# A change to a kernel

A Trainium2 kernel in raw Bass. Each change is traced through the code before it is run; then its result is given, and at the end why.

## The inputs

From the reference program:

~~~python
D_MODEL = 1024
BATCH = 1
SEQ = 1024
DEPTH = 1
DEC_BATCH = 1
DEC_SEQ = 256
PAST_LEN = 128
GRID_W = 64
CHUNK = 128
A_GROUPS = 4
A_WIDTH = 512
A_GC = A_WIDTH // A_GROUPS
POOL_WINDOWS = (2, 4, 8, 16)
B_WIDTH = 512
B_GC = B_WIDTH // len(POOL_WINDOWS)
N_HEADS = 8
N_KV_HEADS = 2
HEAD_DIM = 64
C_WIDTH = N_HEADS * HEAD_DIM
KV_WIDTH = N_KV_HEADS * HEAD_DIM
Q_BLOCK = 128
ROPE_THETA = 10000.0
ROPE_PAIRS_AXIS = HEAD_DIM // 4
D_WIDTH = 512
CONV_W = 3
N_BRANCHES = 4
A_COLS = 2 * A_WIDTH
B_COLS = B_WIDTH
C_COLS = C_WIDTH + 2 * KV_WIDTH
D_COLS = 3 * D_WIDTH
G_COLS = N_BRANCHES * D_MODEL
OFF_A = 0
OFF_B = OFF_A + A_COLS
OFF_C = OFF_B + B_COLS
OFF_D = OFF_C + C_COLS
OFF_G = OFF_D + D_COLS
N_IN = OFF_G + G_COLS
N_EXPERTS = 16
D_FF_EXPERT = 1024
EC_CAPACITY = 2
ALPHA = (2 * DEPTH) ** 0.25
BETA = (8 * DEPTH) ** -0.25
LN_EPS = 1e-5
RMS_EPS = 1e-6
kernel_name = 'hybrid_bidir_encoder_two_groups'
_drawn_inputs = setup_inputs
def setup_inputs(seed: int = 0) -> dict:
    key = jax.random.key(seed)
    ks = iter(jax.random.split(key, 40))
    def nrm(shape, scale):
        return jax.random.normal(next(ks), shape, jnp.float32) * scale
    L, D, E, F = DEPTH, D_MODEL, N_EXPERTS, D_FF_EXPERT
    return {
        'x_prompt': nrm((BATCH, SEQ, D), 1.0),
        'x_sample': nrm((DEC_BATCH, DEC_SEQ, D), 1.0),
        'c_prompt': nrm((BATCH, D), 1.0),
        'c_sample': nrm((DEC_BATCH, D), 1.0),
        'w_ada': nrm((L, D, 6 * D), 0.5 * D ** -0.5),
        'b_ada': nrm((L, 6 * D), 0.02),
        'w_in': nrm((L, D, N_IN), D ** -0.5),
        'a_ln_g': 1.0 + nrm((L, A_WIDTH), 0.02),
        'a_ln_b': nrm((L, A_WIDTH), 0.02),
        'a_ws': nrm((L, A_GROUPS, CHUNK, CHUNK), CHUNK ** -0.5),
        'a_bs': 1.0 + nrm((L, A_GROUPS, CHUNK), 0.02),
        'b_wg': nrm((L, len(POOL_WINDOWS), B_GC, B_GC), B_GC ** -0.5),
        'b_scale': 1.0 + nrm((L, B_WIDTH), 0.02),
        'c_q_g': 1.0 + nrm((L, HEAD_DIM), 0.02),
        'c_k_g': 1.0 + nrm((L, HEAD_DIM), 0.02),
        'd_conv': nrm((L, CONV_W, D_WIDTH), CONV_W ** -0.5),
        'p_a': nrm((L, A_WIDTH, D), A_WIDTH ** -0.5),
        'p_b': nrm((L, B_WIDTH, D), B_WIDTH ** -0.5),
        'p_c': nrm((L, C_WIDTH, D), C_WIDTH ** -0.5),
        'p_d': nrm((L, D_WIDTH, D), D_WIDTH ** -0.5),
        'w_o': nrm((L, D, D), BETA * D ** -0.5),
        'ln1_g': 1.0 + nrm((L, D), 0.02),
        'ln1_b': nrm((L, D), 0.02),
        'r_w': nrm((L, D, E), D ** -0.5),
        'r_b': nrm((L, E), 0.01),
        'e_w1': nrm((L, E, D, F), D ** -0.5),
        'e_w3': nrm((L, E, D, F), D ** -0.5),
        'e_w2': nrm((L, E, F, D), BETA * F ** -0.5),
        'ln2_g': 1.0 + nrm((L, D), 0.02),
        'ln2_b': nrm((L, D), 0.02),
    }
def setup_inputs(seed=0):
    import zlib
    import numpy as np
    out = dict(_drawn_inputs(seed))
    spreads = {}
    factors = {'b_ada': 4.297,
     'a_ln_g': 64.0,
     'a_ln_b': 64.0,
     'a_bs': 60.763,
     'b_scale': 50.0,
     'c_q_g': 48.327,
     'c_k_g': 48.604,
     'ln1_g': 7.636,
     'ln1_b': 7.703,
     'r_b': 64.0,
     'ln2_g': 7.608,
     'ln2_b': 8.024,
     'r_w': 4.212,
     'e_w1': 4.263,
     'e_w3': 3.973,
     'e_w2': 3.961}
    for name, (base, spread) in spreads.items():
        noise = np.random.default_rng([zlib.crc32(name.encode()), seed]).standard_normal(out[name].shape)
        drawn = base * np.exp(spread * noise) if base else spread * noise
        out[name] = __import__('jax').numpy.asarray(drawn.astype(out[name].dtype))
    for name, factor in factors.items():
        out[name] = (out[name] * factor).astype(out[name].dtype)
    return out
~~~

## The kernel

This version passes the check below. Parts that the changes do not touch are left out, as marked.

~~~python
import itertools
from contextlib import ExitStack
import numpy as np
import concourse.bass as bass
from concourse import mybir
F32 = mybir.dt.float32
U32 = mybir.dt.uint32
ALU = mybir.AluOpType
ACT = mybir.ActivationFunctionType
AX = mybir.AxisListType
ds = bass.ds
P = 128
T_PROMPT, T_SAMPLE = 1024, 256
# ... lines 14 to 17 left out
D = 1024
KD = D // P
W_BR = 512
KB = W_BR // P
# ... lines 22 to 29 left out
NE = 16
CAP_P, CAP_S = 2 * T_PROMPT // NE, 2 * T_SAMPLE // NE
CAP = CAP_P + CAP_S
# ... lines 33 to 40 left out
class Chain:
    def __init__(self, eng, sem):
        self.eng, self.sem, self.n, self.base = eng, sem, 0, 0
    def did(self, instruction):
        instruction.then_inc(self.sem, 1)
        self.n += 1
    def settle(self):
        self.eng.wait_ge(self.sem, self.base + self.n)
    def enter(self, i, per_turn):
        self.before, self.per = self.n, per_turn
        self.base, self.n = self.before + i * per_turn, 0
# ... lines 52 to 54 left out
def build(nc, x, c, w_ada, b_ada, w_in, a_ln_g, a_ln_b, a_ws, a_bs, b_wg, b_scale, c_q_g, c_k_g,
          d_conv, p_all, w_o, ln1_g, ln1_b, r_w, r_b, e_w1, e_w3, e_w2, ln2_g, ln2_b,
          rope, inv_count, out):
    with ExitStack() as ctx:
        def sb(name, shape, dt=F32):
            return ctx.enter_context(nc.sbuf_tensor(name, shape, dt))
        def sem(name):
            return ctx.enter_context(nc.semaphore(name))
        def sems(names):
            return [sem(name) for name in names.split()]
# ... lines 65 to 85 left out
        RQ = sb("RQ", [P, 8960])
        RV = sb("RV", [P, 5120])
        RY = sb("RY", [P, 5120])
        RW = sb("RW", [P, 3072])
        RT = sb("RT", [P, 7040])
        RC = sb("RC", [P, 2048])
# ... lines 92 to 120 left out
        PS = ctx.enter_context(nc.psum_tensor("PS", [P, 8, 512], F32))
# ... lines 122 to 138 left out
        HT, KH = T // 2, KD // 2
# ... lines 140 to 148 left out
        s2, s3, s4 = (RT[:, 4288 + 512 * i:4800 + 512 * i].rearrange("p (k n) -> p k n", k=KH) for i in range(3))
# ... lines 150 to 168 left out
        sums, inverse = small[:, 32:36], small[:, 36:40]
# ... lines 170 to 193 left out
        PT, ST = T_PROMPT // P, T_SAMPLE // P
# ... lines 195 to 200 left out
        affT = RT[0:TK, 0:HALF]
# ... lines 202 to 204 left out
        lpart_ps, lpart_sb = PS[:, 6, 128:256], RT[:, 5120:5248]
# ... lines 206 to 208 left out
        top_v, top_f = RT[0:TK, 512:640], RT[0:TK, 640:768]
        top_i = sb("top_i", [TK, CAP_P], U32)
        top_ranks = RT[:, 768:960].rearrange("p (a n) -> p a n", a=2)
        first_wins, index_gap = RT[:, 960:960 + NE], RT[:, 976:976 + NE]
        idx_p, idx_s = sb("idx_p", [P, NE], U32), sb("idx_s", [CAP_S, NE], U32)
        gate_p, gate_s = sb("gate_p", [P, NE]), sb("gate_s", [P, NE])
        get_idx_p, get_idx_s = sb("get_idx_p", [P, 1], U32), sb("get_idx_s", [CAP_S, 1], U32)
        add_idx_p, add_idx_s = sb("add_idx_p", [P, 1], U32), sb("add_idx_s", [P, 1], U32)
        QW = D // 4
# ... lines 218 to 220 left out
        w_half = [RV[:, 0:4096].rearrange("p (k n) -> p k n", k=KD)]
        w_half += [R1[:, 4096 * c:4096 * c + 4096].rearrange("p (k n) -> p k n", k=KD) for c in (4, 3, 2, 1, 0)]
        xg_p, xg_s = RQ[:, 0:D], RQ[0:CAP_S, D:2 * D]
        xgT, gT = (RQ[:, 2048 + 1280 * i:3328 + 1280 * i].rearrange("p (k n) -> p k n", k=KD) for i in range(2))
        g2_p, g2_s = RQ[:, 4608:4608 + D], RQ[:, 5632:5632 + QW]
        out_p, out_s = RQ[:, 5888:6912], RQ[:, 6912:6912 + QW]
        silu = [RQ[:, 7168 + CAP * s:7168 + CAP * (s + 1)] for s in range(2)]
        xt_p = PS[:, 0:2, :].rearrange("p a (b n) -> p (a b) n", n=P)
        xt_s = PS[:, 2, 0:KD * CAP_S].rearrange("p (k n) -> p k n", k=KD)
# ... lines 230 to 235 stand in the diff
        ln2g_b, ln2b_b = row(RY, 0), row(RY, 1)
        y_in = [row(RT, 1 + i) for i in range(5)] + [row(RW, i) for i in range(3)] + [row(RC, i) for i in range(ST)]
        chosen_in, y_spent = row(RY, 2), [row(RY, 3), row(RY, 4)]
        Y_LOADS = ((0,), (1,), (2, 3), (4, 5), (6, 7), (8, 9))
        nth_last = lambda i: i if i < PT else i + 1
        mod2_by_feature, mod2_rows_turned = sems("mod2_by_feature mod2_rows_turned")
        mod2_rows_copied, mod2_rows_stored = sems("mod2_rows_copied mod2_rows_stored")
        row_constants_in, w_o_in, x1_scaled = sems("row_constants_in w_o_in x1_scaled")
        sample_rows_in, router_w_in = sems("sample_rows_in router_w_in")
        y_row_stored, h2_row_stored = [sem("y_row_stored0"), sem("y_row_stored1")], [sem("h2_row_stored0"), sem("h2_row_stored1")]
        merged_tile_taken, w_o_product_done, y_gated, x_added = sems("merged_tile_taken w_o_product_done y_gated x_added")
        var2_ready, rstd2_ready, x1_ready, h2_ready = sems("var2_ready rstd2_ready x1_ready h2_ready")
        h2_turned, h2T_copied, logits_done, logit_max_ready = sems("h2_turned h2T_copied logits_done logit_max_ready")
        route_exp_done, affinity_ready, affinity_turned = sems("route_exp_done affinity_ready affinity_turned")
        affinity_copied = sem("affinity_copied")
        top_found, top_turned, top_copied, ramp_and_half2_reversed = sems("top_found top_turned top_copied ramp_and_half2_reversed")
        choice_ready, sample_choice_ready, sample_y_kept = sems("choice_ready sample_choice_ready sample_y_kept")
        sample_ab_done, sample_silu_done, sample_g_ready = sems("sample_ab_done sample_silu_done sample_g_ready")
        sample_g_turned, sample_gT_ready = sems("sample_g_turned sample_gT_ready")
        affT_filled, router_zeroed, logit_parts_done = sems("affT_filled router_zeroed logit_parts_done")
# ... lines 256 to 269 stand in the diff
        pair_weights_in, p_tiles_in = [sem("pair_weights_in0"), sem("pair_weights_in1")], sem("p_tiles_in")
        weight_sums_ready, token_sums_ready = sems("weight_sums_ready token_sums_ready")
        p_sums_ready, y_sums_ready = sems("p_sums_ready y_sums_ready")
        block_done, block_used, gate_ready, merge_added, conv_taken, conv_done = sems("block_done block_used gate_ready merge_added conv_taken conv_done")
        spatial_done, spatial_used, ya_ready = sems("spatial_done spatial_used ya_ready")
        pooled_by_pool, pooled_by_dve = sems("pooled_by_pool pooled_by_dve")
        branch_constants_in = sem("branch_constants_in")
        scores_done, score_max_ready, exp_done = sems("scores_done score_max_ready exp_done")
        inverse_ready, scaled_by_pool, scaled_by_act, prob_turned = sems("inverse_ready scaled_by_pool scaled_by_act prob_turned")
        probT_by_act, probT_by_dve, weighted_done, y_c_ready = sems("probT_by_act probT_by_dve weighted_done y_c_ready")
# ... lines 280 to 283 left out
        def gate_pairs(branch):
            return [Pair("gate", (COL_G + branch * D + 256 * i, COL_G + branch * D + 256 * i + P), 2 * i, branch, i) for i in range(4)]
# ... lines 286 to 301 left out
        def next_block(banks):
            bank = min(range(banks), key=lambda i: last_in_bank[i])
# ... lines 304 to 308 left out
        P_USE = ("p11", "p21", "p22", "p12")
# ... lines 310 to 341 left out
        setup_rows_in, silu_c_done, setup_rows_turned = sems("setup_rows_in silu_c_done setup_rows_turned")
        columns_ready = sem("columns_ready")
        w_ada_in = [sem(f"w_ada_in{m}") for m in range(4)]
        mod_ready_to_multiply, mod_parts_done = sems("mod_ready_to_multiply mod_parts_done")
        mod_parts_copied = sem("mod_parts_copied")
        mod_summed, mod_ready = sems("mod_summed mod_ready")
# ... lines 348 to 350 left out
        ws_in_sem, ws_turned = sems("ws_in_sem ws_turned")
        x_tile_in = [sem("x_tile_in0"), sem("x_tile_in1")]
        var_ready, rstd_ready, xh_ready, xh_turned = sems("var_ready rstd_ready xh_ready xh_turned")
        h_tile_ready, h_joined = sems("h_tile_ready h_joined")
        z1_done, z2_done, z3_done, z_copied, v_gelu_ready = sems("z1_done z2_done z3_done z_copied v_gelu_ready")
        qk_rotated, v_normed, v_ready, qk_turned, qk_copied = sems("qk_rotated v_normed v_ready qk_turned qk_copied")
        vector_own, pool_own = sems("vector_own pool_own")
        block = ctx.enter_context(nc.Block())
# ... lines 359 to 388 left out
        def _(sp):
# ... lines 390 to 460 left out
            sp.dma_start(wo_first, w_o[0:D - P, :].rearrange("(k p) n -> p k n", p=P)).then_inc(w_o_in, 16)
            sp.dma_start(wo_last, w_o[D - P:D, :]).then_inc(w_o_in, 16)
# ... lines 463 to 472 left out
            everywhere(sh2_b[1], mod_rows[1, D:2 * D]).then_inc(sample_rows_in, 16)
            everywhere(sc2_b[1], mod_rows[1, 2 * D:3 * D]).then_inc(sample_rows_in, 16)
# ... lines 475 to 481 left out
            def rows_turn(i, more, between=None):
                for s in range(2):
                    t = 2 * i + s
                    at = sp.snap(256 * i + P * s) if not isinstance(i, int) else 256 * i + P * s
                    if more:
                        sp.wait_ge(x_added, t + 1)
                        sp.dma_start(x_row[s], x[ds(at + 256, P), :]).then_inc(x_tile_in[s], 16)
                    sp.wait_ge(x1_scaled, t + 1)
                    sp.dma_start(y_rows[ds(at, P), :], xa_row[s]).then_inc(y_row_stored[s], 16)
# ... lines 491 to 494 left out
                    sp.dma_start(h2_rows[ds(at, P), :], h2_row[s]).then_inc(h2_row_stored[s], 16)
            HALVES = ((e_w1, 0), (e_w3, 0), (e_w1, 512), (e_w3, 512), (e_w2, 0), (e_w2, 512))
            def load_half(e, c):
                w, lo = HALVES[c]
                sp.dma_start(w_half[c], w[ds(e, 1), :, lo:lo + 512].rearrange("a (k p) n -> p (a k) n", p=P)) \
                  .then_inc(expert_half_in[c], 16)
# ... lines 501 to 520 left out
            for part in (1, 2):
                load_half(0, part)
# ... lines 523 to 531 left out
            for part in (3, 4, 5):
                load_half(0, part)
            everywhere(g2_p, mod_rows[0, 3 * D:4 * D]).then_inc(last_rows_in, 16)
            for j in range(4):
                sp.dma_start(g2_s[32 * j:32 * j + 32, :], mod_rows[1, 3 * D + QW * j:3 * D + QW * (j + 1)]
                             .rearrange("(a n) -> a n", a=1).to_broadcast([32, QW])).then_inc(last_rows_in, 16)
            for s in range(ST):
# ... lines 539 to 546 left out
            sp.wait_ge(sample_ab_done, 1)
            for part in range(4):
                load_half(1, part)
            sp.wait_ge(w2_product_done, 3)
# ... lines 551 to 558 stand in the diff
                sp.dma_start(y_in[t], y_rows[P * t:P * t + P, :]).then_inc(y_landed[t][0], 16)
            for t in range(PT):
                if t == PT - 2:
                    sp.wait_ge(out_s_added, 16 * NE)
                    for i in range(PT, TILES):
                        sp.dma_start(y_in[i], y_rows[P * i:P * i + P, :]).then_inc(y_landed[i][0], 16)
                sp.wait_ge(last_ready, t + 1)
# ... lines 566 to 575 stand in the diff
            columns = itertools.cycle(range(16))
            def carrier():
                at = next(columns)
                own.did(pool.tensor_tensor(carried[:, at:at + 1], half[:, 0:1], half[:, 1:2], ALU.add))
# ... lines 580 to 591 left out
            def turn(i, ahead, front=False):
                for s in range(2):
# ... lines 594 to 599 left out
                    pool.tensor_copy(hT[:, :, ds(i * 256 + s * P, P)], h_tile[s]).then_inc(h_joined, 1)
# ... lines 601 to 605 left out
                    v = vln[:, ds(t, 1), :].rearrange("p a n -> p (a n)")
# ... lines 607 to 634 left out
            for g, w in ((0, WINDOWS[0]), (2, WINDOWS[2])):
# ... lines 636 to 645 left out
                src, dst, a = sum_a, sum_b, 1
                while 2 * a < w:
                    own.settle()
                    own.did(pool.tensor_tensor(dst[:, 2 * a:n - 2 * a], src[:, a:n - 3 * a], src[:, 3 * a:n - a], ALU.add))
                    src, dst, a = dst, src, 2 * a
# ... lines 651 to 659 left out
                for at, lo, m in SEGS:
                    pool.tensor_tensor(y1[:, g, lo + 8:lo + m - 8], src[:, at + 8:at + m - 8], z_pad[:, at + 8:at + m - 8],
                                       ALU.subtract).then_inc(pooled_by_pool, 1)
# ... lines 663 to 666 left out
            def take(i, s):
                carrier()
                pool.tensor_copy(m_tile[s], merged[:, :, ds(256 * i + P * s, P)]).then_inc(merged_tile_taken, 1)
# ... lines 670 to 698 left out
            def gather_first(dst, rows, idx, kept, wait, count):
                indexed(0, ((idx[:, :], kept),), wait, count)
                pool.indirect_dma_start(out=dst, out_offset=None, in_=rows,
                                        in_offset=bass.IndirectOffsetOnAxis(ap=idx[:, 0:1], axis=0)).then_inc(rows_gathered, 16)
            def gather(e, wait, count):
                indexed(e, ((get_idx_p[:, :], idx_p), (get_idx_s[:, :], idx_s)), wait, count)
                for dst, idx in ((xg_p, get_idx_p), (xg_s, get_idx_s)):
                    pool.indirect_dma_start(out=dst, out_offset=None, in_=h2_rows,
                                            in_offset=bass.IndirectOffsetOnAxis(ap=idx[:, 0:1], axis=0)).then_inc(rows_gathered, 16)
            def scatter(e, first=False):
                for idx, kept, ready, added, src, dst in (
# ... lines 710 to 715 left out
                    pool.indirect_dma_start(out=dst, out_offset=bass.IndirectOffsetOnAxis(ap=idx[:, 0:1], axis=0),
                                            in_=src, in_offset=None, compute_op=ALU.add).then_inc(added, 16)
# ... lines 718 to 733 left out
            with pool.Fori(2, NE - 1) as e:
                own.enter(e - 2, per)
# ... lines 736 to 742 left out
            indexed(NE - 1, ((add_idx_p[:, :], idx_p),), out_p_added, 16 * (NE - 1))
            pool.indirect_dma_start(out=chosen_in, out_offset=None, in_=y_rows,
                                    in_offset=bass.IndirectOffsetOnAxis(ap=add_idx_p[:, 0:1], axis=0)).then_inc(rows_gathered, 16)
# ... lines 746 to 749 left out
            pool.indirect_dma_start(out=y_rows.rearrange("t (q n) -> (t q) n", n=QW), out_offset=bass.IndirectOffsetOnAxis(ap=add_idx_s[:, 0:1], axis=0),
                                    in_=out_s, in_offset=None, compute_op=ALU.add).then_inc(out_s_added, 16)
            last_power(PT - 1)
            power2(var3_ready, rstd3_ready, ln_cols(2, 1), PT + 1)
# ... lines 754 to 760 stand in the diff
        def _(act):
            act.wait_ge(setup_rows_in, 64)
            act.activation(rows_in[0:16, :], rows_in[0:16, :], ACT.Silu).then_inc(silu_c_done, 1)
            def keep_part1(m):
# ... lines 765 to 767 left out
                act.activation(part_sb[m % 2], part_ps[m % 2], ACT.Copy).then_inc(mod_parts_copied, 1)
# ... lines 769 to 774 left out
            def modulate(i, s, group):
                t = 2 * i + s
                act.wait_ge(xh_turned, t + 1)
                if not (isinstance(i, int) and i == 0):
# ... lines 779 to 781 left out
            def keep_qk(i, s, turned=tp):
                act.wait_ge(qk_turned, 2 * i + s + 1)
                act.activation(qT[:, :, ds(i * 256 + s * P, P)], turned[s][:, 0:4, :], ACT.Copy)
                act.activation(kT[:, :, ds(i * 256 + s * P, P)], turned[s][:, 4:6, :], ACT.Copy).then_inc(qk_copied, 1)
            def exp(st):
                v = st.n % 2
                for u in range(2):
# ... lines 789 to 791 left out
                    act.activation(st.prob(u), score_ps[u][:, 0:st.keys], ACT.Exp,
                                   bias=small[:, u:u + 1], scale=HD ** -0.5,
                                   accum_out=sums[:, 2 * v + u:2 * v + u + 1]).then_inc(exp_done, 1)
            def scale(st):
# ... lines 796 to 798 left out
                act.activation(p, p, ACT.Copy, scale=inverse[:, 2 * v + 1:2 * v + 2]).then_inc(scaled_by_act, 1)
            def turn(i, group):
                first = isinstance(i, int) and i == 0
                for s in range(2):
# ... lines 803 to 806 left out
                    act.activation(z_qkv[s][:, 0:512], z1, ACT.Copy).then_inc(z_copied, 1)
# ... lines 808 to 810 left out
                    act.activation(z_qkv[s][:, 512:768], z2, ACT.Copy).then_inc(z_copied, 1)
# ... lines 812 to 843 left out
            def copy_turned(st):
                for f, (u, b0, nb, bank) in enumerate(st.fills[:st.half]):
# ... lines 846 to 848 left out
                    act.activation(probT[st.n % 2][:, b0:b0 + nb, st.heads[u] // 4, :],
                                   PS[:, bank, 0:nb * P].rearrange("p (b n) -> p b n", n=P), ACT.Copy).then_inc(probT_by_act, 1)
            def keep_part(st):
# ... lines 852 to 859 left out
                act.activation(part2_sb, part2_ps[not st.prompt], ACT.Copy).then_inc(mod_parts_copied, 1)
# ... lines 861 to 869 left out
            def pair(pr):
                curve = {"gate": ACT.Sigmoid, "u": ACT.Gelu_apprx_tanh}.get(pr.kind)
                m, src, _ = pr.block["P1"]
# ... lines 873 to 880 left out
                act.activation(part_of(pr, c2), src, ACT.Copy).then_inc(block_used, 1)
                if not pr.n:
                    act.wait_ge(mod2_rows_turned, 1)
                    act.activation(rows_in[0:64, :], modr_ps, ACT.Copy).then_inc(mod2_rows_copied, 1)
# ... lines 885 to 890 left out
                if pr.both:
                    m, src, _ = pr.block["Q1"]
# ... lines 893 to 895 left out
                    act.activation(part_of(pr, d2), src, ACT.Copy).then_inc(block_used, 1)
                if pr.mixed:
                    for q, name in enumerate(MIX):
                        m, src, _ = pr.block[name]
                        act.wait_ge(block_done, m + 1)
                        act.wait_ge(block_used, m)
                        act.activation(quarter_of(y1, q // 2, q % 2), src, ACT.Copy, scale=colT[:, 76 + q // 2:77 + q // 2]).then_inc(block_used, 1)
            for pr in pairs:
                pair(pr)
            def route(part, t):
                s, sample = t % 2, t >= PT
                if part == "x1":
# ... lines 908 to 910 left out
                    act.activation(xa_row[s], (x1s_row if sample else x1_row)[s], ACT.Copy, scale=ALPHA).then_inc(x1_scaled, 1)
                elif part == "h":
# ... lines 913 to 915 left out
                    act.activation(h2sT if sample else h2T[s], h2ts_ps if sample else h2t_ps, ACT.Copy).then_inc(h2T_copied, 1)
                elif part == "part":
                    act.wait_ge(logit_parts_done, t + 1)
                    act.activation(lpart_sb, lparts_ps if sample else lpart_ps, ACT.Copy).then_inc(logit_parts_copied, 1)
                elif part == "aff":
                    act.wait_ge(affinity_turned, t + 1)
                    row, col = t * P // HALF * 32, t * P % HALF
                    act.activation(affT[row:row + NE, col:col + P], affT_ps[row:row + NE, :], ACT.Copy).then_inc(affinity_copied, 1)
# ... lines 924 to 928 left out
            act.activation(m_tile[0], merged[:, :, 0:P], ACT.Copy).then_inc(first_merged_tile_taken, 1)
            act.wait_ge(affT_filled, 1)
            route("x1", 0)
            for t in range(PT - 2):
# ... lines 933 to 936 left out
                route("part", t)
# ... lines 938 to 941 left out
            route("part", PT - 2)
# ... lines 943 to 945 left out
            act.activation(m_tile[1], merged[:, :, T - P:T], ACT.Copy).then_inc(merged_tile_taken, 1)
# ... lines 947 to 950 left out
            route("part", PT - 1)
# ... lines 952 to 959 left out
            for s in range(ST):
                act.wait_ge(w_o_product_done, PT + s + 1)
                act.activation(x1s_row[s], y_ps[s], ACT.Copy).then_inc(sample_y_kept, 1)
            def silu_of(e, j, n):
# ... lines 964 to 970 stand in the diff
                if more:
                    act.wait_ge(xg_p_turned, e + 2)
                    act.activation(xgT[:, :, 0:CAP_P], xt_p, ACT.Copy).then_inc(xgT_p_copied, 1)
            route("x1", PT)
            act.wait_ge(xg_p_turned, 1)
            act.activation(xgT[:, :, 0:CAP_P], xt_p, ACT.Copy).then_inc(xgT_p_copied, 1)
            silu_of(0, 0, CAP_P)
            route("h", PT)
            route("part", PT)
# ... lines 980 to 986 left out
            route("part", PT + 1)
            silu_of(0, 4, CAP_P)
            route("exp", PT + 1)
            silu_of(0, 5, CAP_P)
            route("aff", PT + 1)
            silu_of(0, 6, CAP_P)
            silu_of(0, 7, CAP_P)
            act.wait_ge(sample_ab_done, 1)
            act.wait_ge(gT_ready, 8)
            act.activation(silu_s, abs_ps[:, 0, :], ACT.Silu).then_inc(sample_silu_done, 1)
            act.wait_ge(xg_p_turned, 2)
# ... lines 998 to 1003 stand in the diff
            def squared(i):
                act.wait_ge(y_mean_ready, i + 1)
                if i >= 2:
                    act.wait_ge(y_squared, i - 1)
                act.activation(y_spent[i % 2], y_in[i], ACT.Square, bias=last_cols(i)[:, 1:2], accum_out=last_cols(i)[:, 2:3]).then_inc(y_squared, 1)
# ... lines 1009 to 1027 left out
        @block.vector
        def _(dve):
            own = Chain(dve, vector_own)
            def norm_stats(src, cols, bn, n):
                for j in range(n // 512):
                    own.did(dve.bn_stats(bn[:, 6 * j:6 * j + 6], src[:, 512 * j:512 * j + 512]))
# ... lines 1034 to 1042 left out
            def ln_x_apply(s, tile_before, rs_count, first):
# ... lines 1044 to 1047 left out
                dve.tensor_scalar(xh[s], x_in[s], cols[:, 0:1], cols[:, 7:8], ALU.subtract, ALU.mult).then_inc(xh_ready, 1)
# ... lines 1049 to 1079 left out
            def invert(st, u):
                at = 2 * (st.n % 2) + u
                dve.wait_ge(exp_done, 2 * st.n + u + 1)
                dve.reciprocal(inverse[:, at:at + 1], sums[:, at:at + 1]).then_inc(inverse_ready, 1)
# ... lines 1084 to 1170 left out
            def copy_turned(st, f):
                u, b0, nb, bank = st.fills[st.half + f]
# ... lines 1173 to 1212 left out
            def summed(pr, name):
                m, src, _ = pr.block[name]
# ... lines 1215 to 1232 left out
            def gated(pr, k):
# ... lines 1234 to 1242 left out
                else:
                    m, src, _ = pr.block[P_USE[k]]
# ... lines 1245 to 1251 left out
            def p_summed(pr, name):
                m, src, _ = pr.block[name]
# ... lines 1254 to 1272 left out
            def y_block_sums(b):
                y, sums, half = y_of[b], y_sums[b], KB // 2
# ... lines 1275 to 1313 left out
            def pooling(g):
# ... lines 1315 to 1325 left out
                src, dst, a = sum_a, sum_b, 1
                while 2 * a < w:
                    own.settle()
                    own.did(dve.tensor_tensor(dst[:, 2 * a:n - 2 * a], src[:, a:n - 3 * a], src[:, 3 * a:n - a], ALU.add))
                    src, dst, a = dst, src, 2 * a
# ... lines 1331 to 1428 left out
            def stats(src, cols, done):
# ... lines 1430 to 1435 left out
                dve.tensor_scalar(cols[:, 7:8], cols[:, 1:2], LN_EPS, None, ALU.add).then_inc(done, 1)
# ... lines 1437 to 1440 left out
            def spread(dst, cols, offset, done):
                dve.scalar_tensor_tensor(out=dst, in0=dst, scalar=cols[:, 7:8], in1=offset,
                                         op0=ALU.mult, op1=ALU.add).then_inc(done, 1)
# ... lines 1444 to 1536 left out
            def share_sum(j):
                f, bank = 2 * j + 2, 2 * j
                dve.wait_ge(gate_ready, GATES + 2 * j + 2)
                dve.wait_ge(merged_tile_taken, TILES - 1)
                own.did(dve.tensor_tensor(share_gate, share_gate, PS[:, bank:bank + 2, T_SAMPLE:2 * T_SAMPLE], ALU.mult))
# ... lines 1542 to 1545 left out
            for r in range(0, CAP_P, 8):
                sort_round(slice(0, 64), HALF, r, CAP_P)
# ... lines 1548 to 1557 left out
            own.did(dve.tensor_tensor(index_gap, top_ranks[:, 1, 0:NE], flip_ps[:, 1, :], ALU.subtract))
            dve.tensor_tensor(gate_p[:, :], top_ranks[:, 0, 0:NE], flip_ps[:, 0, :], ALU.max).then_inc(choice_ready, 1)
            own.settle()
            own.did(dve.tensor_tensor(index_gap, index_gap, first_wins, ALU.mult))
# ... lines 1562 to 1568 stand in the diff
                if not (isinstance(e, int) and e == 0):
                    dve.wait_ge(out_s_added, 16 * e)
                dve.scalar_tensor_tensor(out=out_s, in0=os_ps, scalar=gate_s[:, ds(e, 1)], in1=g2_s,
                                         op0=ALU.mult, op1=ALU.mult).then_inc(out_s_ready, 1)
            def prompt_out(e, done, between=None):
                for h in range(2):
                    if h and between:
                        between()
                    dve.wait_ge(w2_product_done, done + h)
                    if h == 0 and not (isinstance(e, int) and e == 0):
                        dve.wait_ge(out_p_added, 16 * e)
                    last = dve.scalar_tensor_tensor(out=out_p[:, 512 * h:512 * h + 512], in0=op_ps[h], scalar=gate_p[:, ds(e, 1)],
                                                    in1=g2_p[:, 512 * h:512 * h + 512], op0=ALU.mult, op1=ALU.mult)
                    if h == 0:
                        own.did(last)
                last.then_inc(out_p_ready, 1)
# ... lines 1585 to 1597 stand in the diff
            sample_norm(1, 0)
            gated_silu(0, 0, CAP_P)
            sample_norm(1, 1)
# ... lines 1601 to 1612 left out
            for r in (0, 8):
                sort_round(slice(64, 96), T_SAMPLE, r, CAP_S)
            gated_silu(0, 6, CAP_P)
            for r in (16, 24):
                sort_round(slice(64, 96), T_SAMPLE, r, CAP_S)
# ... lines 1618 to 1626 left out
            dve.tensor_copy(gate_s[:, :], top_ranks[:, 0, 64:64 + NE]).then_inc(sample_choice_ready, 1)
            dve.tensor_scalar(idx_q[:, :], top_ranks[:, 1, 64:64 + NE], 4.0, quarter[:, 0:1], ALU.mult, ALU.add).then_inc(sample_choice_ready, 1)
            dve.tensor_copy(idx_s[:, :], top_ranks[0:CAP_S, 1, 64:64 + NE]).then_inc(sample_choice_ready, 1)
            dve.wait_ge(last_rows_in, 80)
            def sample_g():
                xs_copied(0)
                dve.wait_ge(sample_silu_done, 1)
                dve.tensor_tensor(silu_s, silu_s, abs_ps[:, 1, :], ALU.mult).then_inc(sample_g_ready, 1)
                dve.wait_ge(sample_g_turned, 1)
                dve.tensor_copy(gT[:, :, CAP_P:CAP].rearrange("p (q c) n -> p c q n", c=2), gs_ps).then_inc(sample_gT_ready, 1)
            prompt_out(0, 1, sample_g)
            dve.wait_ge(sample_choice_ready, 1)
            sample_out(0, 3)
# ... lines 1640 to 1647 stand in the diff
                dve.tensor_scalar(last_cols(i)[:, 1:2], last_cols(i)[:, 0:1], -1.0 / D, None, ALU.mult).then_inc(y_mean_ready, 1)
            def centred(i):
                dve.wait_ge(y_squared, i + 1)
                dve.tensor_scalar(last_cols(i)[:, 3:4], last_cols(i)[:, 2:3], 1.0 / D, LN_EPS, ALU.mult, ALU.add).then_inc(var3_ready, 1)
                y = y_in[i]
                dve.scalar_tensor_tensor(out=y, in0=y, scalar=last_cols(i)[:, 1:2], in1=ln2g_b,
                                         op0=ALU.add, op1=ALU.mult).then_inc(y_centred, 1)
            def finished(i):
                dve.wait_ge(rstd3_ready, nth_last(i) + 1)
                dve.wait_ge(y_centred, i + 1)
                y = y_in[i]
                dve.scalar_tensor_tensor(out=y, in0=y, scalar=last_cols(i)[:, 3:4], in1=ln2b_b,
# ... lines 1660 to 1666 stand in the diff
                own.did(dve.scalar_tensor_tensor(out=out_p[:, cols], in0=op_ps[h], scalar=gate_p[:, NE - 1:NE], in1=g2_p[:, cols],
                                                 op0=ALU.mult, op1=ALU.mult))
                own.settle()
                own.did(dve.tensor_tensor(out_p[:, cols], out_p[:, cols], chosen_in[:, cols], ALU.add))
                own.settle()
                own.did(dve.bn_stats(bn2[:, 6 * h:6 * h + 6], out_p[:, cols]))
            for j in range(KD):
# ... lines 1674 to 1692 left out
                elif j == 7:
                    finished(3)
                    mean(6)
                    centred(5)
# ... lines 1697 to 1703 stand in the diff
            finished(7)
            chosen_half(0)
            chosen_half(1)
# ... lines 1707 to 1712 left out
            centre(out_p, out_p, cols, ln2g_b)
# ... lines 1714 to 1716 left out
            spread(out_p, cols, ln2b_b, last_ready)
# ... lines 1718 to 1721 left out
        @block.tensor
        def _(pe):
# ... lines 1724 to 1779 left out
            def turn(i, more=True):
                first = isinstance(i, int) and i == 0
                for s in range(2):
# ... lines 1783 to 1786 left out
                    for dst, lo, n, done, freed, cnt in ((z1, 0, 512, z1_done, z_copied, 2 * t - 1), (z2, 512, 256, z2_done, z_copied, 2 * t),
# ... lines 1788 to 1790 left out
                        elif dst is not z1:
                            pe.wait_ge(wz_in[1 if dst is z2 else 2], 16)
# ... lines 1793 to 1797 left out
                        last.then_inc(done, 1)
# ... lines 1799 to 2027 left out
            def share(f, at={}):
                bank = f - 2
# ... lines 2030 to 2033 left out
                if bank < 4:
                    pe.wait_ge(y_gated, PT - 1 if bank < 2 else PT)
# ... lines 2036 to 2066 left out
            def turn_xp(e):
                pe.wait_ge(rows_gathered, 32 * e + (32 if not isinstance(e, int) or e else 16))
# ... lines 2069 to 2078 left out
            def gated_pair(e, j, m, n, wait):
                c = 2 * (j // 4) + m
                if wait and j % 4 == 0:
                    pe.wait_ge(expert_half_in[c], 16 * e + 16)
                for k in range(KD):
                    last = pe.matmul(ab_ps[j % 2][:, m, 0:n], w_half[c][:, k, (j % 4) * P:(j % 4 + 1) * P], xgT[:, k, 0:n],
                                     start=k == 0, stop=k == KD - 1)
                return last
            def sample_product(e):
                for k in range(KD):
                    for j in range(4):
                        last = pe.matmul(os_ps[32 * j:32 * j + 32, :], gT[:, k, CAP_P:CAP], w_half[4 + j // 2][:, k, QW * (j % 2):QW * (j % 2) + QW],
                                         start=k == 0, stop=k == KD - 1)
                last.then_inc(w2_product_done, 1)
            def prompt_product(e, between=None, at={}):
                for h in range(2):
                    if h and between:
                        between()
                    for k in range(KD):
                        if (h, k) in at:
# ... lines 2099 to 2104 stand in the diff
                for j in range(KD):
                    pe.wait_ge(gT_ready, 8 * e + j - 1)
# ... lines 2107 to 2112 stand in the diff
                pe.wait_ge(out_s_ready, e)
                for h in range(2):
# ... lines 2115 to 2122 stand in the diff
                pe.transpose(top_ps[:, 1, 64:96], top_f[64:96, :], ident[64:96, 64:96]).then_inc(top_turned, 1)
            between = {
                (0, 1): lambda: turn_h(0, PT, h2s_row, h2ts_ps), (1, 0): lambda: logits_part(0, PT, [h2sT, h2sT], lparts_ps),
                (1, 1): lambda: logits(PT, logits_ps), (2, 1): lambda: turn_aff(0, PT),
                (3, 1): lambda: turn_h(1, PT + 1, h2s_row, h2ts_ps), (4, 0): lambda: logits_part(1, PT + 1, [h2sT, h2sT], lparts_ps),
                (4, 1): lambda: logits(PT + 1, logits_ps), (5, 1): lambda: turn_aff(1, PT + 1)}
            pe.wait_ge(sample_y_kept, ST)
            turn_xp(0)
            pe.wait_ge(xgT_p_copied, 1)
            for j in range(KD):
                if j >= 2:
                    pe.wait_ge(gT_ready, j - 1)
                for m in range(2):
                    last = gated_pair(0, j, m, CAP_P, True)
                    if m:
                        last.then_inc(ab_done, 1)
                    if (j, m) in between:
                        between[j, m]()
            turn_top()
            for h in range(2):
                pe.wait_ge(expert_half_in[4 + h], 16)
            pe.wait_ge(gT_ready, 8)
            pe.wait_ge(choice_ready, 2)
            def sample_gated():
# ... lines 2147 to 2155 left out
                last.then_inc(sample_ab_done, 1)
            def turn_sample_g():
                pe.wait_ge(sample_g_ready, 1)
# ... lines 2159 to 2212 left out
~~~

## The check

Each version is built for the chip and then run in the instruction-level simulator with its race detector on. The run must end, and the outputs must be finite and agree with the reference within bounds. A version can fail by a data race, a semaphore race, a deadlock, NaN or inf, wrong values, a read of memory that it has not written, or a refusal by the build. The simulator fills memory that was never written with NaN and refuses most reads of bytes that still belong to an earlier tile.

## Change 1, to the kernel above

~~~diff
--- before.py
+++ after.py
@@ -230,6 +230,18 @@
         ab_ps = [PS[:, 3 + s, 0:2 * CAP].rearrange("p (a n) -> p a n", a=2) for s in range(2)]
         op_ps = [PS[:, 5 + h, :] for h in range(2)]
         os_ps = PS[:, 7, 0:QW]
+        HP, HF = P // 2, KD // 2
+        block_ps = [PS[:, bank, :] for bank in (0, 1, 5, 6)]
+        w2_sum = [r.rearrange("p (k n) -> p k n", k=HF) for r in (RT[:, 0:2048], RT[:, 2048:4096], RT[:, 4096:6144], RC[:, :])]
+        g_sum = [RW[:, 2048 + 256 * i:2304 + 256 * i].rearrange("p (k n) -> p k n", k=HF) for i in range(4)]
+        first_and_u3, right_cols, left_cols, crossed6_5 = (RW[:, 512 * i:512 * i + 512] for i in range(4))
+        crossed3_1 = RT[:, 6144:6656]
+        g11, g12 = gT[:, 0:HF, 0:HP], gT[:, HF:KD, 0:HP]
+        g21, g22 = gT[:, 0:HF, HP:P], gT[:, HF:KD, HP:P]
+        u11, u21 = w_half[4][:, 0:HF, :], w_half[4][:, HF:KD, :]
+        u12, u22 = w_half[5][:, 0:HF, :], w_half[5][:, HF:KD, :]
+        silus_before = lambda e: 0 if isinstance(e, int) and e == 0 else 13 * e - 5
+        w2_before = lambda e: 5 * e - 2
         abs_ps = PS[:, 3, :].rearrange("p (m n) -> p m n", m=2)
         silu_s = RQ[:, 7488:7488 + QW]
         gs_ps = PS[:, 4, 0:QW].rearrange("p (c q n) -> p c q n", c=2, q=4)
@@ -256,14 +268,14 @@
         logit_parts_copied, first_merged_tile_taken = sems("logit_parts_copied first_merged_tile_taken")
         expert_half_in = [sem(f"expert_half_in{c}") for c in range(6)]
         rows_gathered, xg_p_turned, xgT_p_copied, xgT_s_copied = sems("rows_gathered xg_p_turned xgT_p_copied xgT_s_copied")
-        ab_done, silu_done, gT_ready, w2_product_done = sems("ab_done silu_done gT_ready w2_product_done")
+        ab_done, silu_or_part_copied, gT_ready, w2_product_done = sems("ab_done silu_or_part_copied gT_ready w2_product_done")
         out_p_ready, out_s_ready, last_rows_in = sems("out_p_ready out_s_ready last_rows_in")
         out_p_added, out_s_added = sems("out_p_added out_s_added")
         xg_s_turned = sem("xg_s_turned")
         y_tile_in, out_stored = [sem(f"y_tile_in{i}") for i in range(len(Y_LOADS))], sem("out_stored")
         y_landed = [(y_tile_in[n], 16 * len(group)) for n, group in enumerate(Y_LOADS) for i in group]
         last_gains_in = sem("last_gains_in")
-        chosen_rows_stored, sample_stored = sems("chosen_rows_stored sample_stored")
+        final_rows_stored, w2_sums_ready = sems("final_rows_stored w2_sums_ready")
         y_summed, y_mean_ready, y_squared, var3_ready = sems("y_summed y_mean_ready y_squared var3_ready")
         rstd3_ready, y_centred, last_ready = sems("rstd3_ready y_centred last_ready")
         h_kept_moved = sem("h_kept_moved")
@@ -551,8 +563,8 @@
             for part in (4, 5):
                 load_half(1, part)
             with sp.Fori(2, NE) as e:
-                for part, (done, n) in enumerate(((ab_done, 4), (ab_done, 4), (ab_done, 8), (ab_done, 8), (w2_product_done, 2), (w2_product_done, 3))):
-                    sp.wait_ge(done, (8 * e - 8 if done is ab_done else 3 * e - 3) + n)
+                for part, (done, n) in enumerate(((ab_done, 4), (ab_done, 4), (ab_done, 8), (ab_done, 8), (w2_product_done, 3), (w2_product_done, 5))):
+                    sp.wait_ge(done, (8 * e - 8 if done is ab_done else w2_before(e - 1)) + n)
                     load_half(e, part)
             sp.wait_ge(out_p_added, 16 * (NE - 1))
             for t in range(PT):
@@ -566,10 +578,9 @@
                 sp.dma_start(out[P * t:P * t + P, :], y_in[t]).then_inc(out_stored, 16)
             for t in range(PT, TILES):
                 sp.wait_ge(last_ready, nth_last(t) + 1)
-                sp.dma_start(out[P * t:P * t + P, :], y_in[t]).then_inc(sample_stored, 16)
+                sp.dma_start(out[P * t:P * t + P, :], y_in[t]).then_inc(final_rows_stored, 16)
             sp.wait_ge(out_stored, 16 * PT)
-            sp.wait_ge(sample_stored, 16 * ST)
-            sp.wait_ge(chosen_rows_stored, 16)
+            sp.wait_ge(final_rows_stored, 16 * ST + 16)
         @block.gpsimd
         def _(pool):
             own = Chain(pool, pool_own)
@@ -754,7 +765,7 @@
             pool.wait_ge(out_stored, 16 * PT)
             pool.wait_ge(last_ready, PT + 1)
             pool.indirect_dma_start(out=out, out_offset=bass.IndirectOffsetOnAxis(ap=add_idx_p[:, 0:1], axis=0),
-                                    in_=out_p, in_offset=None).then_inc(chosen_rows_stored, 16)
+                                    in_=out_p, in_offset=None).then_inc(final_rows_stored, 16)
             for i in range(PT, TILES):
                 last_power(i)
         @block.scalar
@@ -964,7 +975,7 @@
                 act.wait_ge(ab_done, 8 * e + j + 1)
                 if not (isinstance(e, int) and e == 0 and j < 2):
                     act.wait_ge(gT_ready, 8 * e + j - 1)
-                act.activation(silu[j % 2][:, 0:n], ab_ps[j % 2][:, 0, 0:n], ACT.Silu).then_inc(silu_done, 1)
+                act.activation(silu[j % 2][:, 0:n], ab_ps[j % 2][:, 0, 0:n], ACT.Silu).then_inc(silu_or_part_copied, 1)
             def expert(e, more):
                 for j in range(KD):
                     silu_of(e, j, CAP)
@@ -998,6 +1009,11 @@
             act.activation(xgT[:, :, 0:CAP_P], xt_p, ACT.Copy).then_inc(xgT_p_copied, 1)
             with act.Fori(1, NE - 1) as e:
                 expert(e, True)
+                for block, src, dst, to in ((2, block_ps[0][0:HP, :], first_and_u3, 0), (2, block_ps[0][0:HP, :], crossed3_1, HP),
+                                            (4, block_ps[2][0:HP, :], crossed6_5, HP), (4, block_ps[2][HP:P, :], crossed6_5, 0),
+                                            (5, block_ps[3][HP:P, :], crossed3_1, 0)):
+                    act.wait_ge(w2_product_done, w2_before(e) + block)
+                    act.activation(dst[to:to + HP, :], src, ACT.Copy).then_inc(silu_or_part_copied, 1)
             def summed(i):
                 act.wait_ge(*y_landed[i])
                 act.activation(y_in[i], y_in[i], ACT.Copy, accum_out=last_cols(i)[:, 0:1]).then_inc(y_summed, 1)
@@ -1562,7 +1578,7 @@
             own.settle()
             dve.tensor_tensor(idx_p[:, :], index_gap, flip_ps[:, 1, :], ALU.add).then_inc(choice_ready, 1)
             def gated_silu(e, j, n):
-                dve.wait_ge(silu_done, 8 * e + j + 1)
+                dve.wait_ge(silu_or_part_copied, silus_before(e) + j + 1)
                 dve.tensor_tensor(gT[:, j, 0:n], silu[j % 2][:, 0:n], ab_ps[j % 2][:, 1, 0:n], ALU.mult).then_inc(gT_ready, 1)
             def sample_out(e, done):
                 dve.wait_ge(w2_product_done, done)
@@ -1585,13 +1601,60 @@
             def xs_copied(e):
                 dve.wait_ge(xg_s_turned, e + 1)
                 dve.tensor_copy(xgT[:, :, CAP_P:CAP], xt_s).then_inc(xgT_s_copied, 1)
-            def expert(e, more, between=None):
+            def w2_sums(e, i):
+                dst = w2_sum[i]
+                a, b = ((u12, u11), (u22, w2_sum[0]), (u22, u12), (u21, w2_sum[1]))[i]
+                if i == 0:
+                    for c in (4, 5):
+                        dve.wait_ge(expert_half_in[c], 16 * e + 16)
+                else:
+                    dve.wait_ge(w2_sums_ready, 8 * e - 8 + i)
+                dve.tensor_tensor(dst, a, b, ALU.subtract).then_inc(w2_sums_ready, 1)
+            def g_sums(e):
+                s1, s2, s3, s4 = g_sum
+                dve.wait_ge(gT_ready, 8 * e + 8)
+                dve.tensor_tensor(s3, g11, g21, ALU.subtract).then_inc(w2_sums_ready, 1)
+                dve.tensor_tensor(s1, g21, g22, ALU.add).then_inc(w2_sums_ready, 1)
+                dve.wait_ge(w2_sums_ready, 8 * e - 8 + 6)
+                dve.tensor_tensor(s2, s1, g11, ALU.subtract).then_inc(w2_sums_ready, 1)
+                dve.wait_ge(w2_sums_ready, 8 * e - 8 + 7)
+                dve.tensor_tensor(s4, g12, s2, ALU.subtract).then_inc(w2_sums_ready, 1)
+            def blocks_out(e):
+                low, high = slice(0, HP), slice(HP, P)
+                done, copied = w2_before(e), silus_before(e) + 8
+                dve.wait_ge(w2_product_done, done + 2)
+                dve.wait_ge(silu_or_part_copied, copied + 2)
+                own.did(dve.tensor_tensor(first_and_u3[high, :], crossed3_1[high, :], block_ps[0][high, :], ALU.add))
+                dve.wait_ge(silu_or_part_copied, copied + 3)
+                own.settle()
+                own.did(dve.tensor_tensor(first_and_u3[high, :], first_and_u3[high, :], crossed6_5[high, :], ALU.add))
+                own.settle()
+                own.did(dve.tensor_tensor(left_cols, first_and_u3, block_ps[1], ALU.add))
+                dve.wait_ge(silu_or_part_copied, copied + 4)
+                own.did(dve.tensor_tensor(right_cols, first_and_u3, block_ps[2], ALU.add))
+                own.settle()
+                own.did(dve.tensor_tensor(right_cols[low, :], right_cols[low, :], crossed6_5[low, :], ALU.add))
+                dve.wait_ge(out_p_added, 16 * e)
+                own.did(dve.scalar_tensor_tensor(out=out_p[:, 0:512], in0=left_cols, scalar=gate_p[:, ds(e, 1)],
+                                                 in1=g2_p[:, 0:512], op0=ALU.mult, op1=ALU.mult))
+                dve.wait_ge(w2_product_done, done + 5)
+                own.settle()
+                own.did(dve.tensor_tensor(right_cols[low, :], right_cols[low, :], block_ps[3][low, :], ALU.add))
+                dve.wait_ge(silu_or_part_copied, copied + 5)
+                own.settle()
+                own.did(dve.tensor_tensor(right_cols[low, :], right_cols[low, :], crossed3_1[low, :], ALU.add))
+                own.settle()
+                dve.scalar_tensor_tensor(out=out_p[:, 512:D], in0=right_cols, scalar=gate_p[:, ds(e, 1)],
+                                         in1=g2_p[:, 512:D], op0=ALU.mult, op1=ALU.mult).then_inc(out_p_ready, 1)
+            def expert(e):
                 for j in range(KD):
                     gated_silu(e, j, CAP)
-                if more:
-                    xs_copied(e + 1)
-                sample_out(e, 3 * e + 1)
-                prompt_out(e, 3 * e + 2, between)
+                    if 3 <= j < 7:
+                        w2_sums(e, j - 3)
+                g_sums(e)
+                xs_copied(e + 1)
+                sample_out(e, w2_before(e) + 1)
+                blocks_out(e)
             for piece in range(4):
                 sample_norm(0, piece)
             dve.wait_ge(choice_ready, 2)
@@ -1640,8 +1703,8 @@
             xs_copied(1)
             dve.wait_ge(last_gains_in, 32)
             with dve.Fori(1, NE - 1) as e:
-                own.enter(e - 1, 1)
-                expert(e, True)
+                own.enter(e - 1, 8)
+                expert(e)
                 own.leave(NE - 2)
             def mean(i):
                 dve.wait_ge(y_summed, i + 1)
@@ -1660,7 +1723,7 @@
                                          op0=ALU.mult, op1=ALU.add).then_inc(last_ready, 1)
             def chosen_half(h):
                 cols = slice(512 * h, 512 * h + 512)
-                dve.wait_ge(w2_product_done, 3 * NE - 1 + h)
+                dve.wait_ge(w2_product_done, w2_before(NE - 1) + 2 + h)
                 if not h:
                     dve.wait_ge(out_p_added, 16 * (NE - 1))
                     dve.wait_ge(rows_gathered, 32 * NE + 16)
@@ -1697,7 +1760,7 @@
                     finished(4)
                     mean(7)
             centred(6)
-            sample_out(NE - 1, 3 * NE - 2)
+            sample_out(NE - 1, w2_before(NE - 1) + 1)
             finished(5)
             centred(7)
             finished(6)
@@ -2099,6 +2162,20 @@
                             at[h, k]()
                         last = pe.matmul(op_ps[h], gT[:, k, 0:CAP_P], w_half[4 + h][:, k, :], start=k == 0, stop=k == KD - 1)
                     last.then_inc(w2_product_done, 1)
+            def block_products(e):
+                s1, s2, s3, s4 = g_sum
+                t1_, t2_, t3_, t4_ = w2_sum
+                for n, (dst, low, high, sums) in enumerate(zip(block_ps, ((g11, u11), (g12, u21), (s2, t2_)), ((s3, t3_), (g22, t4_), (s1, t1_)), (5, 5, 7))):
+                    pe.wait_ge(w2_sums_ready, 8 * e - 8 + sums)
+                    for k in range(HF):
+                        for at, (g, w) in ((0, low), (HP, high)):
+                            last = pe.matmul(dst[at:at + HP, :], g[:, k, :], w[:, k, :], start=k == 0, stop=k == HF - 1)
+                    last.then_inc(w2_product_done, 1)
+                pe.wait_ge(w2_sums_ready, 8 * e)
+                for k in range(HF // 2):
+                    for at, kk in ((0, k), (HP, HF // 2 + k)):
+                        last = pe.matmul(block_ps[3][at:at + HP, :], s4[:, kk, :], u22[:, kk, :], start=k == 0, stop=k == HF // 2 - 1)
+                last.then_inc(w2_product_done, 1)
             def expert(e, more):
                 pe.wait_ge(xgT_p_copied, e + 1)
                 pe.wait_ge(xgT_s_copied, e + 1)
@@ -2107,6 +2184,7 @@
                     for m in range(2):
                         last = gated_pair(e, j, m, CAP, True)
                     last.then_inc(ab_done, 1)
+                pe.wait_ge(out_p_ready, e)
                 if more:
                     turn_xp(e + 1)
                     turn_xs(e + 1)
@@ -2115,8 +2193,11 @@
                     pe.wait_ge(expert_half_in[4 + h], 16 * e + 16)
                 pe.wait_ge(gT_ready, 8 * e + 8)
                 sample_product(e)
-                pe.wait_ge(out_p_ready, e)
-                prompt_product(e)
+                if more:
+                    pe.wait_ge(xgT_p_copied, e + 2)
+                    block_products(e)
+                else:
+                    prompt_product(e)
             def turn_top():
                 pe.wait_ge(top_found, 2)
                 pe.transpose(top_ps[:, 0, 64:96], top_v[64:96, :], ident[64:96, 64:96])
~~~

### Trace

1. Hunks, in order.
 - Definitions: block banks 0, 1, 5, 6; `w2_sum` in RT[0:6144] and RC; `g_sum` in RW[2048:3072]; four combining rows in RW[0:2048]; `crossed3_1` in RT[6144:6656]; quarter views of gT and `w_half[4]`, `w_half[5]`; `silus_before`, `w2_before`.
 - Semaphores: `silu_done` is renamed; `sample_stored` and `chosen_rows_stored` become `final_rows_stored`; `w2_sums_ready` is new.
 - SP: reload waits for halves 4 and 5, and the closing wait.
 - Pool: the final scatter's semaphore.
 - ACT: the silu increment's name and five PSUM copies per loop turn.
 - DVE: the `gated_silu` count, `w2_sums`, `g_sums`, `blocks_out`, `own.enter(e - 1, 8)`, and the last expert's counts.
 - PE: `block_products`, an earlier `out_p_ready` wait, and a new `xgT_p_copied` wait.

2. Product counts. Expert 0 gives one sample and two prompt increments, 3 in all; `w2_before(1)` = 3. A looped expert gives 1 + 3 + 1 = 5, so e=7 starts at 33 and e=15 at 73. For e=1 the sample is 4 and the blocks are 5, 6, 7, 8. The last expert's `w2_before(NE - 1) + 2 + h` gives 75 and 76, its two prompt halves. These agree.

3. ACT counts. Eight silus in expert 0, then 8 + 5 = 13 per turn: `13 * e - 5` is 8 at e=1, 86 at e=7 and 190 at e=15. Fourteen turns give 8 + 182 = 190. The five copies of turn e are `silus_before(e) + 9` to `+ 13`, matching `copied + 1` to `copied + 5`.

4. DVE's own chain. `blocks_out` calls `own.did` for the first sum, the second sum, `left_cols`, `right_cols`, the low addition of crossed6_5, the left gated output, the bank 6 addition and the crossed3_1 addition: eight. The last instruction increments only `out_p_ready`. `own.enter(e - 1, 8)` agrees. Does `out_p_ready` cover the left half? The final `own.settle()` waits for all eight, the left output included. Yes.

5. Algebra. Write A for the gated rows and B for w2. `g12` is tokens 0:64 and k 4:8; `u21` is k 4:8 and the left columns, so the quarters match. The code forms t1 = B12−B11, t2 = B22−t1, t3 = B22−B12, t4 = B21−t2, s1 = A21+A22, s2 = s1−A11, s3 = A11−A21 and s4 = A12−s2.
 Bank 0 holds P1 low and P7 high; bank 1 holds A12·B21 low and A22·t4 high; bank 5 holds s2·t2 = P6 low and s1·t1 = P5 high; bank 6 holds two k halves of s4·B22.
 `first_and_u3` high becomes P1+P7+P6. Left low is P1+A12·B21, which is C11; left high adds A22·(B21−t2), which is C21 with its sign right. Right high is U3+P5 = C22. Right low is P1+P6+P5 plus both halves of P3 = C12. The crossed copies go to the half where each term is used.

6. Sums before reads. Per turn, `w2_sums_ready` advances for t1 to t4 at 1 to 4, s3 at 5, s1 at 6, s2 at 7 and s4 at 8. Blocks 0 and 1 wait for 5, which covers t3, t4 and s3; block 2 waits for 7, covering s1 and s2; the last waits for `8 * e`, which is 8 within the turn. Each dependent subtraction waits for its operand: t2 for 1, t4 for 3, s2 for 6, s4 for 7.

7. Does `left_cols` read bank 1 too early, with only `done + 2` waited? Bank 1 finishes at `done + 3`. DVE first waits for `copied + 3`, and ACT's third copy waits for `w2_before(e) + 4`. The Trainium skill states that matmuls complete in program order, so bank 1 is complete. Bank 5 is read after `copied + 4`, hence after both ACT copies of it.

8. PSUM collisions. After `done + 5`, DVE may read bank 6 partitions 0:64 while ACT reads 64:128. The Trainium skill's PSUM page says different quadrants of one bank may be accessed together. Bank 0's DVE read follows both ACT copies through `copied + 2`. The two interleaved accumulation groups of a bank occupy quadrants 0–1 and 2–3, so one `start` does not clear the other's bits.

9. Bank reuse. `turn_xp(e + 1)` writes banks 0 and 1, then `pe.wait_ge(xgT_p_copied, e + 2)` holds the blocks until ACT has copied them. Two copies precede the loop and turn e adds copy e + 2. On the next turn `pe.wait_ge(out_p_ready, e)` stands before `turn_xp`, so all DVE reads of the previous blocks, and the ACT reads DVE waited on, are over. The last expert's `prompt_product` is behind it too.

10. SBUF reuse between turns. DVE rewrites t, s and gT only after `blocks_out` waited for `done + 5`, past all PE reads. ACT rewrites `first_and_u3` after a product that follows `out_p_ready`, past all DVE reads. SP reloads half 4 at n=3: u11 and u21 are last read in blocks 0 and 1, and DVE's reads of them precede block 0. Half 5 waits for 5, past u22's last use. At e=2 these are 6 and 8, both from expert 1.

11. End of the loop. SP loads `y_in` into RT and RW after `out_p_added` reaches 240; that follows expert 14's `out_p_ready`, so the new scratch is dead. RC loads later still.

12. Start of the loop. RT[0:2048] overlaps affT and top_ranks; the printed DVE reads for gate_s, idx_q and idx_s precede the loop. Whether every omitted user of RT, RW and RC has finished, a DMA out of those rows for instance, is not shown; the layout of `xa_row` and `h2_row` is left out.

13. Deadlock? PE at e waits for expert e−1's output, which needs expert e−1's products, already issued, and the scatter of e−2. DVE's wait for halves 4 and 5 of e depends only on expert e−1. ACT's copies need PE, whose blocks need only ACT's earlier xgT copy and DVE's sums, all placed before `blocks_out`. No cycle is visible; the pool loop body is partly left out.

14. Operand legality. Matmul outputs start at 0 or 64 with 64 columns. DVE's paired SBUF inputs start in the same quadrant each time. ACT moves 64 partitions between starts 0 and 64; the Trainium skill does not prohibit different input and output starts. `block` is rebound only inside ACT's function. Sizes fit: `g_sum` ends at RW 3072 and `crossed3_1` at RT 6656 of 7040. The number of semaphores is unchanged.

15. `final_rows_stored` receives 16 from each of two SP stores and 16 from the pool scatter. Its single wait is for 48, the full total, so no partial mix satisfies it.

16. Weighing: counts, algebra and reuse close. The riskiest new access is the block products' overwrite of banks 0 and 1, closed by `pe.wait_ge(xgT_p_copied, e + 2)` and the earlier `out_p_ready` wait. What remains is the unseen earlier use of RT, RW and RC. The forecast is a pass.

Verdict before the run: it passes the check (chance of passing: 77 in 100).

### Result

The version failed with a semaphore race.

~~~text
SemaphoreRace: SP (I-482) increments semaphore 174:final_rows_stored from 16 to 32 and is not ordered after Pool (I-12192)'s wait for it >= 16, which can be met by Pool (I-1030) (incremented it to 16) and also by this update: on hardware the wait may pass after either.
~~~

## Trying a fix

Pool's I-12192 waits for `final_rows_stored` >= 16, and Pool's I-1030, likely the last scatter, brings that 16. No printed Pool line waits on this semaphore, so the wait is likely one for Pool's own DMA. The change also put SP's two sample stores on it. SP's I-482 moves it from 16 to 32, and nothing orders those stores after Pool's wait or after the scatter's completion, so an SP store can meet the wait. Step 15 weighed only SP's wait for 48. The scatter needs a semaphore of its own. Since the merge made room for `w2_sums_ready`, the repair should add none: `out_stored` can take the sample stores. Pool's wait for its 16 * PT precedes `last_power(8)`, on which `finished(8)` and then those stores depend.

~~~diff
--- before.py
+++ after.py
@@ -579,7 +579,7 @@
             for t in range(PT, TILES):
                 sp.wait_ge(last_ready, nth_last(t) + 1)
-                sp.dma_start(out[P * t:P * t + P, :], y_in[t]).then_inc(final_rows_stored, 16)
-            sp.wait_ge(out_stored, 16 * PT)
-            sp.wait_ge(final_rows_stored, 16 * ST + 16)
+                sp.dma_start(out[P * t:P * t + P, :], y_in[t]).then_inc(out_stored, 16)
+            sp.wait_ge(out_stored, 16 * TILES)
+            sp.wait_ge(final_rows_stored, 16)
         @block.gpsimd
         def _(pool):
~~~

`final_rows_stored` now has one increment, so both 16 waits mean the scatter. SP waits for all ten stores at 160. The new risk is Pool's wait for 128 on `out_stored`: the sample stores follow `last_ready` 10, which needs `rstd3_ready` 10, likely raised by `last_power(8)` after that wait. No semaphore is added. A hidden fault in scratch reuse from step 12 remains possible, but the pass is the likelier end. Chance of passing: 84 in 100.

The patched version passed the check.

The patched version passed, so the race is gone; it was not run on a chip. The patch cures the fault: the scatter alone now raises `final_rows_stored`, and the sample stores count on `out_stored`. It adds no wait and no semaphore, and keeps `w2_sums_ready`. The try guessed at what is not printed: `last_power` raising `rstd3_ready`, and a Pool wait for its own DMA.

## Why change 1 failed

One rule decides the case: an increment that a wait for at least a count did not count, and by which that wait can also be met, is safe only when it is ordered after the wait, or after the increments that the wait counted. SP's sample-store increments were ordered after neither. Before the change, `chosen_rows_stored` and `sample_stored` kept the two engines' DMAs on separate counts.

On a chip the Pool wait may pass before the scatter lands. SP still waits for all 48, and no printed Pool instruction afterwards reuses those bytes, so actual harm is unclear.

The trace in hindsight. Step 15 went wrong: "Its single wait is for 48, the full total, so no partial mix satisfies it." The arithmetic for SP's wait is right. The step assumed that SP's was the only wait, and it did not ask whether increments from two engines on one count were ordered.

The printed code showed the gap. SP's sample stores wait for `last_ready` at 10 and 11, which likely puts their issue after the scatter's issue by way of Pool's `last_power`, whose body is left out, but no printed SP line before them waits for the scatter to complete. The Trainium skill's DMA page also advises one semaphore per in-flight slot, because another DMA's increments can fill a partial count. Pool's wait itself is in no printed line, but the sharing alone deserved suspicion.

Step 14 closed ACT's partition move on "does not prohibit", the absence of a rule. The patched version keeps those copies and passed the check. Step 16 left only the earlier use of RT, RW and RC as a risk, and so passed over the merged semaphore; the pass showed no fault in that use. The counts in steps 2 to 4 hold: 3 then 5 products, 13 ACT increments per turn, and eight own increments.

To carry over. When a change merges completion semaphores, check every wait on the count, including one that likely covers an engine's own DMA, and whether each increment that the wait does not count is ordered after the wait, or after the increments that it counts. A final wait for the full total does not settle the partial ones.
